# A change to a kernel

A Trainium2 kernel in Tile. Each change is traced through the code before it is run; then its result is given, and at the end why.

## The inputs

From the reference program:

~~~python
D_MODEL = 1024
BATCH = 1
SEQ = 512
DEPTH = 1
HEAD_DIM = 64
ROPE_DIM = HEAD_DIM // 4
ROPE_THETA = 500000.0
NORM_EPS = 1e-6
ATTN_SCALE = HEAD_DIM ** -0.5
NSA_HEADS = 8
NSA_GROUPS = 2
NSA_REP = NSA_HEADS // NSA_GROUPS
CMP_LEN = 32
CMP_STRIDE = 16
CMP_HIDDEN = 256
SEL_BLOCK = 64
SEL_TOPN = 8
WINDOW = 512
WIN_QBLOCK = 128
NSA_QCHUNK = 64
MOBA_HEADS = 8
MOBA_BLOCK = 256
MOBA_TOPK = 3
MOBA_QCHUNK = 16
PAD_MULT = 256
D_FF = ((-(-8 * D_MODEL // 3)) + 255) // 256 * 256
PLE_DIM = 256
IN_SPLITS = ((NSA_HEADS * HEAD_DIM,) + (NSA_GROUPS * HEAD_DIM,) * 6 + (3 * NSA_HEADS,)
             + (MOBA_HEADS * HEAD_DIM,) * 3 + (D_MODEL, D_MODEL))
IN_COLS = sum(IN_SPLITS)
IN_CUTS = tuple(int(c) for c in np.cumsum(IN_SPLITS)[:-1])
kernel_name = 'hybrid_nsa_moba_swiglu_ple'
_drawn_inputs = setup_inputs
def setup_inputs(seed: int = 0) -> dict:
    key = jax.random.key(seed)
    ks = jax.random.split(key, 25)
    def normal(k, shape, scale):
        return jax.random.normal(k, shape, jnp.float32) * scale
    def gain(k, n):
        return 1.0 + 0.1 * jax.random.normal(k, (DEPTH, n), jnp.float32)
    L, dh = DEPTH, HEAD_DIM
    nsa_w, moba_w = NSA_HEADS * dh, MOBA_HEADS * dh
    return {
        'x': normal(ks[0], (BATCH, SEQ, D_MODEL), 1.0),
        'p': normal(ks[1], (DEPTH, BATCH, SEQ, PLE_DIM), 1.0),
        'positions': jnp.tile(jnp.arange(SEQ, dtype=jnp.int32)[None, :], (BATCH, 1)),
        'g_mix': gain(ks[2], D_MODEL),
        'w_in': normal(ks[3], (L, D_MODEL, IN_COLS), D_MODEL ** -0.5),
        'nsa_q_gain': gain(ks[4], dh),
        'nsa_kc_gain': gain(ks[5], dh),
        'nsa_ks_gain': gain(ks[6], dh),
        'nsa_kw_gain': gain(ks[7], dh),
        'nsa_pe_k': normal(ks[8], (L, CMP_LEN, dh), 0.1),
        'nsa_pe_v': normal(ks[9], (L, CMP_LEN, dh), 0.1),
        'nsa_ck_w1': normal(ks[10], (L, CMP_LEN * dh, CMP_HIDDEN), (CMP_LEN * dh) ** -0.5),
        'nsa_ck_w2': normal(ks[11], (L, CMP_HIDDEN, dh), CMP_HIDDEN ** -0.5),
        'nsa_cv_w1': normal(ks[12], (L, CMP_LEN * dh, CMP_HIDDEN), (CMP_LEN * dh) ** -0.5),
        'nsa_cv_w2': normal(ks[13], (L, CMP_HIDDEN, dh), CMP_HIDDEN ** -0.5),
        'moba_q_gain': gain(ks[14], dh),
        'moba_k_gain': gain(ks[15], dh),
        'w_up_nsa': normal(ks[16], (L, nsa_w, D_MODEL), nsa_w ** -0.5),
        'w_up_moba': normal(ks[17], (L, moba_w, D_MODEL), moba_w ** -0.5),
        'w_out': normal(ks[18], (L, D_MODEL, D_MODEL), D_MODEL ** -0.5),
        'g_ffn': gain(ks[19], D_MODEL),
        'w_ffn_in': normal(ks[20], (L, D_MODEL, 2 * D_FF), D_MODEL ** -0.5),
        'w_ffn_out': normal(ks[21], (L, D_FF, D_MODEL), D_FF ** -0.5),
        'g_ple': gain(ks[22], D_MODEL),
        'w_ple_gate': normal(ks[23], (L, D_MODEL, D_MODEL), D_MODEL ** -0.5),
        'w_ple_proj': normal(ks[24], (L, PLE_DIM, D_MODEL), PLE_DIM ** -0.5),
    }
def setup_inputs(seed=0):
    import zlib
    import numpy as np
    out = dict(_drawn_inputs(seed))
    spreads = {}
    factors = {'nsa_q_gain': 7.878,
     'nsa_kc_gain': 8.0,
     'nsa_ks_gain': 8.0,
     'nsa_kw_gain': 8.0,
     'nsa_pe_k': 8.0,
     'nsa_pe_v': 4.021,
     'moba_q_gain': 7.311,
     'moba_k_gain': 7.804,
     'g_ple': 3.466}
    for name, (base, spread) in spreads.items():
        noise = np.random.default_rng([zlib.crc32(name.encode()), seed]).standard_normal(out[name].shape)
        drawn = base * np.exp(spread * noise) if base else spread * noise
        out[name] = __import__('jax').numpy.asarray(drawn.astype(out[name].dtype))
    for name, factor in factors.items():
        out[name] = (out[name] * factor).astype(out[name].dtype)
    return out
~~~

## The kernel

This version passes the check below. Parts that the changes do not touch are left out, as marked.

~~~python
from contextlib import ExitStack, nullcontext
import numpy as np
import concourse.bass as bass
import concourse.tile as tile
from concourse import mybir
from concourse._compat import with_exitstack
from concourse.masks import make_identity
F32 = mybir.dt.float32
F32R = mybir.dt.float32r
I32 = mybir.dt.int32
AF = mybir.ActivationFunctionType
OP = mybir.AluOpType
AX = mybir.AxisListType
PSUM = bass.MemoryType.PSUM
S = 512
D = 1024
KT = D // 128
QT = S // 128
DH = 64
DFF = 2816
NF = DFF // 128
HF = NF // 2
FQ = HF * 512
NP = NF // 2
IQ = NP * 1024
I_SUMS = [(i * 2048, min(IQ, (i + 1) * 2048)) for i in range(6)]
I_NAMES = ("g11", "g12", "s1", "s2", "s3", "s4", "g22")
I_SRC = dict(s2=("s1", "g11"), s4=("s2", "g12"))
PG_ORDER = ("p11", "p12", "ps1", "ps2", "ps3", "ps4", "p22")
W_ORDER = ("w11", "ws1", "ws4", "ws2", "ws3", "w12", "w22")
IN_ORDER = [(nm, p) for nms, ps_ in ((("g11", "g12"), (0, 1)), (("s1",), (0, 1)), (("s2", "s3", "s4", "g22"), (0, 1))) for p in ps_ for nm in nms]
IN_ORDER += [(nm, p) for p in range(2, NP) for nm in ("g11", "s1", "s2", "g12", "s3", "s4", "g22")]
F_ORDER = ("f11", "f12", "fs2", "fs1", "fs3", "fs4", "f22")
EPS = 1e-6
NCMP = 32
CH = 256
BIG = 1.0e30
WARM = 10
BIG_BUFS = 33
FILL_RATE = (0.95, 0.65, 80)
BEFORE_UM = 3
SCALE = "vvva"
INV_FREQ = [float.fromhex(v) for v in (
    "0x1.0000000000000p+0", "0x1.8d275e0000000p-3", "0x1.3411900000000p-5", "0x1.ddee9c0000000p-8",
    "0x1.72ba440000000p-10", "0x1.1f91f00000000p-12", "0x1.be21880000000p-15", "0x1.5a0f4e0000000p-17")]
def split_two_pi():
    from fractions import Fraction
    rest = Fraction(6283185307179586476925286766559, 10 ** 30)
    parts = []
    for _ in range(6):
        e = 0
        while rest * 2 ** e < 32:
            e += 1
        q = int(rest * 2 ** e)
        parts.append(float(Fraction(q, 2 ** e)))
        rest -= Fraction(q, 2 ** e)
    return parts
class Weights:
    def __init__(self, nc, tc, pool, units):
        self.nc, self.tc, self.pool, self.units = nc, tc, pool, units
        self.last = None
        self.raw, self.done, self.kept = {}, {}, {}
        self.n_raw = self.n_split = self.n_get = 0
        self.depth = 2
    def load(self, upto):
        while self.n_raw < min(upto, len(self.units)):
            i = self.n_raw
            self.n_raw += 1
            key, src, n, how = self.unit(i)
            if src is None:
                continue
            make = self.other if how.get("apart") else self.raw_tile
            t = make(f"wr{i}")
            for a, b in self.pieces(i, n):
                with self.tc.issue_after(self.last) if self.last else nullcontext():
                    self.last = self.nc.sync.dma_start(t[:, a:b], src[:, a:b]).ins
            self.raw[i] = t
    def unit(self, i):
        u = self.units[i]
        return u if len(u) == 4 else (*u, {})
    def raw_tile(self, name):
        return self.pool.tile([128, 1024], F32, name=name, tag="wr", bufs=3)
    def half_tiles(self, i):
        return [self.pool.tile([128, 1024], F32R, name=f"w{x}{i}", tag=f"w{x}", bufs=4) for x in "hl"]
    def pieces(self, i, n):
        return [(0, n // 2), (n // 2, n)] if i == 0 else [(0, n)]
    def parts(self):
        i = self.n_split
        self.load(i + 1)
        self.n_split += 1
        key, src, n, how = self.unit(i)
        if src is None:
            t, more = (self.kept.pop(k) for k in how["sum"])
            self.nc.vector.tensor_tensor(t[:, :n], t[:, :n], more[:, :n], op=OP.add)
        else:
            t = self.raw.pop(i)
        if how.get("keep"):
            self.kept[key] = t
        h, l = how["tiles"](i) if "tiles" in how else self.half_tiles(i)
        self.done[i] = (h, l)
        for a, b in self.pieces(i, n):
# ... lines 102 to 104 left out
    def split(self, upto):
        while self.n_split < min(upto, len(self.units)):
            run(self.parts())
    def ahead(self):
        self.split(self.n_get + 2)
    def get(self, key):
        i = self.n_get
        assert self.units[i][0] == key, (self.units[i][0], key)
        self.n_get += 1
        self.split(i + self.depth)
        self.load(i + 6)
        return self.done.pop(i)
def run(gen):
    for _ in gen:
        pass
def weave(main, side, ratio=1.0, later=None, turn=0):
    acc, alive = 0.0, True
    for n, _ in enumerate(main):
        acc += ratio if later is None or n < turn else later
        while acc >= 1.0 and alive:
            acc -= 1.0
            try:
# ... lines 127 to 132 left out
def delay(gen, n):
    for _ in range(n):
        yield
    yield from gen
def chain(*gens):
    for g in gens:
        yield from g
def ordered(pattern, **gens):
    for c in pattern:
        if c != ".":
            next(gens[c], None)
        yield
    for g in gens.values():
        run(g)
def steps(gen, n):
    for _ in range(n):
        next(gen, None)
class Slabs:
    def __init__(self, make, name, dt=F32R):
        self.make, self.name, self.dt, self.tiles = make, name, dt, {}
    def tile(self, i):
        if i not in self.tiles:
            self.tiles[i] = self.make(f"{self.name}{i}", self.dt)
        return self.tiles[i]
    def __getitem__(self, k):
        return self.tile(k // 2)[:, k % 2, :]
@with_exitstack
def hybrid_kernel(ctx: ExitStack, tc: tile.TileContext, a, out):
    nc = tc.nc
    cp = ctx.enter_context(tc.tile_pool(name="cp", bufs=1))
    big = ctx.enter_context(tc.tile_pool(name="big", bufs=BIG_BUFS))
    wp = ctx.enter_context(tc.tile_pool(name="wp", bufs=3))
    pp = ctx.enter_context(tc.tile_pool(name="pp", bufs=3))
    sp = ctx.enter_context(tc.tile_pool(name="sp", bufs=5))
    ps = ctx.enter_context(tc.tile_pool(name="ps", bufs=1, space=PSUM))
    dp = ctx.enter_context(tc.tile_pool(name="dp", bufs=1, space=bass.MemoryType.DRAM))
    V, A, G, T = nc.vector, nc.scalar, nc.gpsimd, nc.tensor
    fs = {nm: dp.tile([128, FQ], F32, name=nm) for nm in ("fs1", "fs2", "fs3", "fs4")}
    gs = {nm: dp.tile([128, IQ], F32, name=nm) for nm in ("gs1", "gs3")}
    gs.update({nm: dp.tile([128, 2112], F32, name=nm)[:, :2048] for nm in ("gs2", "gs4")})
    wsd = {nm: dp.tile([128, 2112], F32, name=nm)[:, :2048] for nm in ("ws1", "ws2", "ws3", "ws4")}
    pgd = {nm: dp.tile([128, 2112], F32, name=nm)[:, :2048] for nm in ("ps1", "ps2", "ps3", "ps4")}
    ppd = [dp.tile([128, 512], F32, name=f"ppd{i}") for i in range(QT)]
    def t4(name, dt=F32R):
        return big.tile([128, 2, 512], dt, name=name, tag="t4")
    def flat(t):
        return t.rearrange("p a b -> p (a b)")
    def slabs(name, dt=F32R):
        return Slabs(t4, name, dt)
    def t2(name, dt=F32):
        return sp.tile([128, 512], dt, name=name, tag="t2", bufs=6)
    def t5(name, dt=F32):
        return pp.tile([128, 1280], dt, name=name, tag="t5")
    def bank(name, tag, dt=F32):
        return ps.tile([128, 512], dt, name=name, tag=tag, bufs=2)
    def four(name, tags):
        return [bank(f"{name}{t}", tags[t // 2]) for t in range(QT)]
    def small(name, shape, dt=F32, bufs=2):
        return sp.tile(shape, dt, name=name, tag=name.rstrip("0123456789_"), bufs=bufs)
    def mixed(*names):
        for i in range(4):
            for nm in names:
                yield (nm, i), a[nm][i], {"cb": 512, "cc": 560}.get(nm, 1024), dict(apart=nm in ("k1","cb","v1","cc"))
    in_big = dict(tiles=lambda i: [flat(t4(f"w{x}{i}")) for x in "hl"])
    units = [*mixed("qm")]
    units += [(("kvc", i), a["kvc"][i], 1024) for i in range(2)]
    units += [*mixed("km", "k1"), *mixed("cb"), *mixed("v1", "qn"), *mixed("cc"), *mixed("vm")]
    units += [(("ga", i), a["ga"][i], 1024) for i in (*range(8, 16), *range(BEFORE_UM))]
    units += [(("um", i), a["um"][i], 1024) for i in range(4)]
    units += [(("ga", i), a["ga"][i], 1024) for i in range(BEFORE_UM, 8)]
    units += [(("un", i), a["un"][i], 1024) for i in range(4)]
    for nm in W_ORDER:
        src = wsd[nm] if nm in wsd else a[nm]
        units += [((nm, i), src[:, i * 1024:i * 1024 + 1024], 1024, dict(in_big if nm in ("w11", "ws1") else {}, apart=i == 1)) for i in range(2)]
    units.append((("pj", 0), a["pj"][0], 1024))
    for nm, p in IN_ORDER:
        if nm in I_SRC and p > 1:
            units.append(((nm, p), None, 1024, dict(sum=[(k, p) for k in I_SRC[nm]], keep=nm == "s2")))
        else:
            src = a[nm] if nm[0] == "g" else gs["g" + nm]
            how = dict(keep=nm in ("g11", "s1", "g12"), apart=nm in ("s1", "g12")) if p > 1 else dict(apart=p == 1)
            units.append(((nm, p), src[:, p * 1024:(p + 1) * 1024], 1024, how))
    for nm in F_ORDER:
        src = fs[nm] if nm in fs else a[nm]
        for i in range(6):
            n = 1024 if i < 5 else FQ - 5120
            units.append(((nm, i), src[:, i * 1024:i * 1024 + n], n, dict(apart=i % 2 == 1)))
    for nm in PG_ORDER:
        src = pgd[nm] if nm in pgd else a[nm]
        if nm == "ps1":
            units.append((("pj", 1), a["pj"][1], 1024))
        units += [((nm, i), src[:, i * 1024:i * 1024 + 1024], 1024, dict(in_big if nm in ("p11", "p12") else {}, apart=i == 1)) for i in range(2)]
    W = Weights(nc, tc, wp, units)
    W.other = lambda name: t5(name)[:, :1024]
    warm = cp.tile([128, 1], F32, name="warm")
    V.memset(warm, 0.0)
    A.activation(warm, warm, AF.Sin)
    gv = cp.tile([128, 3, KT], F32, name="gv")
    A.dma_start(gv, a["gv"])
    pos_i = cp.tile([128, 5], I32, name="pos_i")
# ... lines 233 to 235 left out
    def norm_split(src, gain, h, l):
        return (A.activation(h, src, AF.Copy, scale=gain).ins,
                V.scalar_tensor_tensor(l, src, gain, h.bitcast(F32), op0=OP.mult, op1=OP.subtract).ins)
    ssum = cp.tile([128, 512], F32, name="ssum")
    def add_square(src, first):
        if first:
            A.activation(ssum, src, AF.Square)
        else:
            q = t2("sqx")
            A.activation(q, src, AF.Square)
            G.tensor_tensor(ssum, ssum, q, op=OP.add)
    ones = cp.tile([128, 128], F32, name="ones")
    V.memset(ones, 1.0)
    wb = bank("warm", "v")
    for _ in range(WARM):
        T.matmul(wb[:, 0:128], ones, ones, start=True, stop=True)
# ... lines 252 to 263 left out
    sq = cp.tile([128, QT], F32, name="sq")
# ... lines 265 to 267 left out
    hg = cp.tile([128, 6, 16], F32, name="hg")
    nc.sync.dma_start(hg, a["hg"].rearrange("(o h) d -> o h d", o=1).broadcast_to([128, 6, 16]))
    kg = cp.tile([128, 6], F32, name="kg")
    nc.sync.dma_start(kg[0:64], a["hgT"])
    pe = cp.tile([128, 2, 16], F32, name="pe")
    nc.sync.dma_start(pe, a["pe"])
    ident = cp.tile([128, 128], F32, name="ident")
    make_identity(nc, ident)
    identr = cp.tile([128, 128], F32R, name="identr")
    V.tensor_copy(identr, ident)
    pos_sum = cp.tile([64, 64], F32, name="pos_sum")
    V.tensor_copy(pos_sum, ident[0:64, 0:64])
    G.affine_select(pos_sum, pos_sum, pattern=[[0, 64]], base=-31, channel_multiplier=1,
                    compare_op=OP.not_equal, fill=1.0)
    half_neg = cp.tile([128, 32], F32, name="half_neg")
    V.memset(half_neg, -0.5)
    big_mask = cp.tile([128, 512], F32, name="big_mask")
    G.memset(big_mask, 0.0)
    G.affine_select(big_mask[:, 384:512], big_mask[:, 384:512], pattern=[[-1, 128]], base=0,
                    channel_multiplier=1, compare_op=OP.is_ge, fill=BIG)
    cmp_one = cp.tile([128, 1, NCMP], F32, name="cmp_one")
    cmp_big = cp.tile([128, QT, NCMP], F32, name="cmp_big")
    G.memset(cmp_one, 1.0)
    G.memset(cmp_big, 0.0)
    for t, f in ((cmp_one, 0.0), (cmp_big, BIG)):
        G.affine_select(t, t, pattern=[[128, t.shape[1]], [-16, NCMP]], base=-31, channel_multiplier=1,
                        compare_op=OP.is_ge, fill=f)
    cs2 = cp.tile([128, 5, 16], F32, name="cs2")
    sn2 = cp.tile([128, 5, 16], F32, name="sn2")
    def rope_tables():
# ... lines 298 to 311 left out
        pi = 3.1415925
        V.tensor_scalar(ang, ang, pi, -pi, op0=OP.min, op1=OP.max)
        ab = small("rb_", [128, 5, 8], bufs=1)
        V.scalar_tensor_tensor(ab, ang, -1.0, ang, op0=OP.mult, op1=OP.max)
# ... lines 316 to 320 left out
    def rms_stats(name, tags="ss", sums=None):
# ... lines 322 to 327 left out
        rn = cp.tile([128, QT], F32, name=name + "rn")
        G.tensor_tensor(rn, ms, half_neg[:, :QT], op=OP.pow)
        rhn = cp.tile([128, QT], F32, name=name + "rh")
# ... lines 331 to 336 left out
        rb = cp.tile([128, 512], F32, name="rb", tag="rb", bufs=1)
        V.tensor_copy(rb, c)
        return rb, rn, rhn
    def natural(nm, n, banks):
        for u in range(4):
            wh, wl = W.get((nm, u))
# ... lines 343 to 354 left out
    def tmm(o, wh, wl, j, h, l, start, stop):
        sl = slice(j * 128, (j + 1) * 128)
        with tc.issue_after(anchors[-1]) if anchors else nullcontext():
            T.matmul(o, wh[:, sl], h, start=start, stop=False)
            T.matmul(o, wh[:, sl], l, start=False, stop=False)
            T.matmul(o, wl[:, sl], h, start=False, stop=stop)
    def ttile(key, o):
        wh, wl = W.get(key)
        for kt in range(KT):
            tmm(o, wh, wl, kt, xh[kt], xl[kt], kt == 0, kt == KT - 1)
            yield
# ... lines 366 to 391 left out
        def rope(g, t0):
            m = g.shape[1]
            e4 = g[p].rearrange("p k (h d) -> p k h d", d=DH)
            w = t2("rope")[p]
            ra = w[:, 0:m * nh * 16].rearrange("p (k h d) -> p k h d", k=m, d=16)
            rc = w[:, 256:256 + m * nh * 16].rearrange("p (k h d) -> p k h d", k=m, d=16)
            tb = lambda t: t.unsqueeze(2).to_broadcast([np_, m, nh, t.shape[2]])
            G.tensor_tensor(ra, e4[:, :, :, 0:16], tb(ct[p, t0:t0 + m]), op=OP.mult)
            G.tensor_tensor(rc[:, :, :, 0:8], e4[:, :, :, 8:16], tb(st[p, t0:t0 + m, 0:8]), op=OP.mult)
            G.tensor_tensor(rc[:, :, :, 8:16], e4[:, :, :, 0:8], tb(st[p, t0:t0 + m, 8:16]), op=OP.mult)
            marks.append(G.tensor_tensor(e4[:, :, :, 0:16], ra, rc, op=OP.add).ins)
# ... lines 403 to 409 left out
    def split_turned(src, hl, gain):
        g = None if gain is None else gain[src[1]]
        x, hi, lo = src[0], hl[src[1]], hl[slice(64, 128) if src[1].start == 0 else slice(0, 64)]
        if g is None:
            A.activation(hi, x, AF.Copy)
            V.tensor_sub(lo, x, hi.bitcast(F32))
        else:
            A.activation(hi, x, AF.Copy, scale=g)
            V.scalar_tensor_tensor(lo, x, g, hi.bitcast(F32), op0=OP.mult, op1=OP.subtract)
    def turned(parts, tag, dst, gain):
        b = bank("tb", tag)
        for t, x in enumerate(parts):
            T.transpose(b[:, tts(t)], x, ident)
        for i in range(2):
            half = slice(64 * i, 64 * i + 64)
            split_turned((b[half], half), dst[:, i], gain)
    swaps = {}
    def swap(src, name, queue):
        if name not in swaps:
            t = swaps[name] = t4("k2" + name)
            queue.dma_start(t[0:64].bitcast(F32), src[64:128].bitcast(F32))
            queue.dma_start(t[64:128].bitcast(F32), src[0:64].bitcast(F32))
    def put_v(src, rn, dst):
        v = src.rearrange("p (h d) -> p h d", d=DH)
        A.activation(dst[:, :, 0:DH], v, AF.Copy, scale=rn)
        V.scalar_tensor_tensor(dst[:, :, DH:128], v, rn, dst[:, :, 0:DH].bitcast(F32), op0=OP.mult, op1=OP.subtract)
    def norm_heads(nm, banks, tables):
        W.ahead()
        es = [t4(f"{nm}e{i}", F32) for i in range(2)]
        return es, head_norm(banks, 8, 128, es, rn0, 0, tables)
    def finish(rest):
        for f in rest:
            f()
            yield
    def heads(es, dst, tags, gain):
        for n in range(4):
            turned([es[t // 2][:, t % 2, n * 128:(n + 1) * 128] for t in range(QT)], tags[n % len(tags)], dst.tile(n), gain)
            yield
# ... lines 448 to 459 left out
    r20 = cp.tile([128, QT], F32, name="r20")
# ... lines 461 to 464 left out
    def gain_tables(i, t0=0, n=QT):
        c, s = (cp.tile([128, n, 16], F32, name=f"g{x}{i}") for x in "cs")
        for o, t, j in ((c, cs2, 0), (s[:, :, 0:8], sn2[:, :, 0:8], 8), (s[:, :, 8:16], sn2[:, :, 8:16], 0)):
            w = o.shape[2]
            G.tensor_tensor(o, t[:, t0:t0 + n], hg[:, i, j:j + w].unsqueeze(1).to_broadcast([128, n, w]), op=OP.mult)
        tables[i] = c, s
    gain_tables(4)
    run(nat)
    QM, KM, QN = slabs("QM"), slabs("KM"), slabs("QN")
# ... lines 474 to 477 left out
    XX = {}
    pes = cp.tile([128, 2, 2, 16], F32R, name="pes")
# ... lines 480 to 509 left out
    GT = slabs("GT", F32)
    def gates(i0, i1, tag="a"):
        for i in range(i0, i1):
            o = bank("ga", tag)
            yield from ttile(("ga", i), o)
            z = GT[i]
            V.tensor_tensor(z, o, rb0, op=OP.mult)
            A.activation(z, z, AF.Tanh)
    KN = [t4(f"KN{i}") for i in range(2)]
    VNt = [t4(f"VN{i}") for i in range(2)]
    VN = [flat(t).rearrange("p (k g d) -> p k g d", k=QT, g=2) for t in VNt]
    ginv = cp.tile([128, QT, 24], F32, name="ginv")
    def kv_chunk(banks, i, gi, tag):
        W.ahead()
        for tt in range(QT):
# ... lines 525 to 535 left out
        def rest():
            split = head_norm([raw[:, tt] for tt in range(QT)], 2, 128, [e], rn0, 0, tables[gi])[0]
            yield
            split()
            yield
            turned([e[:, tt] for tt in range(QT)], tag, KN[i], kg[:, gi:gi + 1])
            yield
# ... lines 543 to 559 left out
    KC = cp.tile([128, 2, 64], F32R, name="KC")
    KCv = KC.rearrange("p g (e c) -> p g e c", e=2)
    VC = flat(t4("VC")).rearrange("p (h d) -> p h d", d=128)
    MI = flat(t4("MI"))
# ... lines 564 to 613 left out
    PC = {}
# ... lines 615 to 652 left out
    def beside(nat, ahead, after, side, wait):
        side = delay(side, wait)
        for u in range(4):
            steps(ahead, 2 + u // 3)
            for _ in range(4):
                next(nat)
                next(side, None)
            steps(after, 2)
        run(chain(nat, after))
        return side
    def transfer(dst, src, **kw):
        with tc.issue_after(marks[-1]):
            G.dma_start(dst, src, **kw)
    def wo_sums():
        for dst, base in (("ws1", "w21"), ("ws2", "w11"), ("ws3", "w21"), ("ws4", "w12")):
            transfer(wsd[dst], a[base])
            yield
        for dst, more in (("ws1", "w22"), ("ws3", "w11"), ("ws2", "ws1"), ("ws4", "ws2")):
            transfer(wsd[dst], wsd[more] if more in wsd else a[more], accum_op=OP.add)
            yield
# ... lines 673 to 691 left out
    for i in range(2):
        swap(KM.tile(i), f"M{i}", nc.sync)
    kn = kv_chunk(cc_b, 1, 3, "a")
    side = ordered("khkhchch.c......kss.ss.ss.s.s", c=cmp_kv(1, "v", "a"), h=qn_h, k=kn, s=cmp_scores())
    def finish_head(pv, h, dst, ybuf):
        tmp = t2("yt")
        A.activation(tmp[0:64], pv[64:128], AF.Copy)
        if h % 2 == 0:
            ybuf[0] = t2("yf")
        y = ybuf[0]
        V.tensor_tensor(y[64 * (h % 2):64 * (h % 2) + 64], pv[0:64], tmp[0:64], op=OP.add)
        if h % 2:
            A.activation(dst[0][h // 2], y, AF.Copy)
            V.tensor_sub(dst[1][h // 2], y, dst[0][h // 2].bitcast(F32))
    mark = cp.tile([128, 24], F32, name="mark")
    P_OFF = [0, 128, 384, 768]
    def attention(jobs):
# ... lines 709 to 758 left out
        def apply(job, st, kb):
            if job["first"] and kb == 0:
                pv[0] = bank("pv", "v")
            o = pv[0][:, kb * 128:]
            cols = slice(st["off", kb], st["off", kb] + S - kb * 128)
            T.matmul(o, job["v"](kb), st.pop(("ph", kb))[:, cols], start=job["first"] and kb == 0, stop=False)
            if kb == 2 and job["last"] and job["cmp"] is not None:
                vc, pc = job["cmp"][0], PC[job["cmp"][1]]
                T.matmul(pv[0], vc, pc[:, 0, :], start=False, stop=False)
                T.matmul(pv[0], vc, pc[:, 1, :], start=False, stop=False)
            T.matmul(o, job["v"](kb), st.pop(("pl", kb))[:, cols], start=False, stop=job["last"] and kb == 2)
        def last_apply(x):
            apply(*x, 2)
            if x[0]["last"]:
                finish_head(pv[0], x[0]["h"], x[0]["dst"], ybuf)
        for i in range(len(jobs) + 2):
            cur = None
            if i < len(jobs):
# ... lines 777 to 779 left out
                k1, k2 = jobs[i]["k"]()
                cur = (jobs[i], {"p": t5("p"), "k1": k1, "k2": k2, "m": small("am_", [128, QT]),
                                 "s": small("as_", [128, QT])})
                score(*cur, (3,))
# ... lines 784 to 809 left out
    YM, YN = [slabs("YMh"), slabs("YMl")], [slabs("YNh"), slabs("YNl")]
    def k_of(src, name, j):
        return lambda: swap(src(), name, A), lambda: (src()[:, j, :], swaps[name][:, j, :])
    jobs = []
    for h in range(8):
        i, hh = divmod(h, 4)
        prep, k = k_of(lambda h=h: KM.tile(h // 2), f"M{h // 2}", h % 2)
        jobs.append(dict(h=h, first=True, last=True, q=QM[h], prep=prep, k=k, dst=YM, gate=None, cmp=None,
                         v=lambda kb, i=i, hh=hh: VM[i][kb // 2][:, kb % 2, hh]))
    for h in range(8):
        g = h // 4
        for kind in range(2):
            prep, k = k_of(lambda kind=kind: KN[kind], f"N{kind}", g)
            jobs.append(dict(h=h, first=kind == 0, last=kind == 1, q=QN[h], prep=prep, k=k, dst=YN,
                             gate=ginv[:, :, 3 * h + 1 + kind], cmp=(VC[:, h, :], g),
                             v=lambda kb, kind=kind, g=g: VN[kind][:, kb, g, :]))
    def up(nm, Y, done):
        for i in range(4):
            wh, wl = W.get((nm, i))
            os = []
            for j in range(2):
                o = bank(nm + "o", "a")
                os.append(o)
                for kt in range(4):
                    tmm(o, wh, wl, j * 4 + kt, Y[0][kt], Y[1][kt], kt == 0, kt == 3)
                    yield
                done(2 * i + j, o)
    def up_moba_done(o, b):
        t = GT[8 + o]
        V.scalar_tensor_tensor(t, t, 1.0, b, op0=OP.add, op1=OP.mult)
    VMt = [[t4(f"VM{i}{k}") for k in range(2)] for i in range(2)]
    VM = [[flat(VMt[i][k]).rearrange("p (k h d) -> p k h d", k=2, d=128) for k in range(2)] for i in range(2)]
# ... lines 842 to 849 left out
            for i in range(2):
                put_v(vm_b[tt][:, i * 256:(i + 1) * 256], rn0[:, tt:tt + 1], VM[i][tt // 2][:, tt % 2])
    run(nat)
    def in_sums():
        for i, (c0, c1) in enumerate(I_SUMS):
            c = slice(c0, c1)
            for dst in ("gs1", "gs3"):
                transfer(gs[dst][:, c], a["g21"][:, c])
                yield
            for dst, more in (("gs1", "g22"), ("gs3", "g11")):
                transfer(gs[dst][:, c], a[more][:, c], accum_op=OP.add)
                yield
            if i < 2:
                next(wo_side)
                yield
            if i == 0:
                for dst, base, more in (("gs2", "g11", "gs1"), ("gs4", "g12", "gs2")):
                    transfer(gs[dst], a[base][:, c])
                    yield
                    transfer(gs[dst], gs[more][:, c], accum_op=OP.add)
                    yield
        for dst, base in PG_SUMS:
            transfer(pgd[dst], a[base])
            yield
    PG_SUMS = (("ps1", "p21"), ("ps3", "p21"), ("ps2", "p11"), ("ps4", "p12"))
    def pg_more():
        for dst, more in (("ps1", "p22"), ("ps3", "p11"), ("ps2", "ps1"), ("ps4", "ps2")):
            transfer(pgd[dst], pgd[more] if more in pgd else a[more], accum_op=OP.add)
            yield
    def out_sums():
        parts = [slice(i * HF * 128, (i + 1) * HF * 128) for i in range(4)]
        for dst, base in (("fs1", "f21"), ("fs2", "f11"), ("fs3", "f21"), ("fs4", "f12")):
            for c in parts:
                transfer(fs[dst][:, c], a[base][:, c])
                yield
        for dst, more in (("fs1", "f22"), ("fs2", "fs1"), ("fs3", "f11"), ("fs4", "fs2")):
            for c in parts:
                transfer(fs[dst][:, c], (fs[more] if more in fs else a[more])[:, c], accum_op=OP.add)
                yield
    fill = chain(gates(8, 16), gates(0, BEFORE_UM), up("um", YM, up_moba_done), gates(BEFORE_UM, 8))
# ... lines 890 to 893 left out
    def up_nsa_done(o, b):
        ta, tb = GT[o], GT[8 + o]
        V.scalar_tensor_tensor(ta, ta, 1.0, b, op0=OP.add, op1=OP.mult)
        (V if o > 5 else G).tensor_tensor(ta, ta, tb, op=OP.add)
    def m_block(k, c):
        return [GT.tile(2 * k + i)[:, :, 256 - 256 * c:512 - 256 * c] for i in range(2)]
    def halves(t):
        t4_ = t.rearrange("p (k n) -> p k n", k=4)
        return [t4_[:, 0:2], t4_[:, 2:4]]
    mo = {}
    def split_m(nm, src):
        h, l = mo[nm] = [flat(t4(f"m{nm}{x}")) for x in "hl"]
        if isinstance(src, list):
            for x, xh_, xl_ in zip(src, halves(h), halves(l)):
                A.activation(xh_, x, AF.Copy)
                V.tensor_sub(xl_, x, xh_.bitcast(F32))
        else:
            A.activation(h, src, AF.Copy)
            V.tensor_sub(l, src, h.bitcast(F32))
    for i in range(4):
        wh, wl = W.get(("un", i))
        os = [bank("uno", "ab"[j]) for j in range(2)]
        for kts in ((range(3), range(3, 4)) if i == 0 else (range(4),)):
            for j in range(2):
# ... lines 918 to 932 left out
    def ple_load(i):
        pin = t4(f"pin{i}", F32)
        A.dma_start(pin, a["pT"].rearrange("k p t -> p k t"))
        return pin
    def ple_input(i, pin):
        h, l = t4(f"PIh{i}"), t4(f"PIl{i}")
        A.activation(h, pin, AF.Copy)
        V.tensor_sub(l, pin, h.bitcast(F32))
        return h, l
    seen = set()
    def mm(o, b, sth, stl, mh, ml, stop):
        T.matmul(o, sth, mh, start=b.name not in seen, stop=False, skip_group_check=True)
        seen.add(b.name)
        T.matmul(o, sth, ml, start=False, stop=False, skip_group_check=True)
        return T.matmul(o, stl, mh, start=False, stop=stop, skip_group_check=True).ins
    def normed(c, name):
        ss, rn = (small(f"{nm}_", [128, 2]) for nm in ("xs", "xr"))
        xs = [flat(t4(f"{name}{tt}", F32)) for tt in (2 * c, 2 * c + 1)]
        for i in range(2):
            A.activation(xs[i], X2[2 * c + i], AF.Square, accum_out=ss[:, i:i + 1])
        V.tensor_scalar(ss, ss, 1.0 / D, EPS, op0=OP.mult, op1=OP.add)
        G.tensor_tensor(rn, ss, half_neg[:, :2], op=OP.pow)
        for i in range(2):
            A.activation(xs[i], X2[2 * c + i], AF.Copy, scale=rn[:, i:i + 1])
        return xs
    def turned_x(xs, tag, put, us=range(4)):
        for u in us:
            b = bank("tx", tag)
            for j in range(2):
                for i in range(2):
                    end = T.transpose(b[:, j * 256 + i * 128:j * 256 + i * 128 + 128],
                                      xs[i][:, (2 * u + j) * 128:(2 * u + j) * 128 + 128], ident)
            for j in range(2):
                put(2 * u + j, b[:, j * 256:j * 256 + 256])
        return end.ins
    COPIED = ("ws1", "ws2")
    WX, WY, WZ = ([bank(f"w{t}{i}", t) for i in range(2)] for t in "sva")
    turn_end, adds = [], []
    def block_product(nm, hl, banks, done, between=None, parts=1):
        ws = [W.get((nm, u)) for u in range(2)]
        h, l = hl
        for t in range(2):
            n = 512 // (parts if t else 1)
            for o in range(0, 512, n):
# ... lines 977 to 986 left out
                done(t, slice(o, o + n))
    def wo_product(nm, x, banks, done, between=None, late=False):
        def add(t, _):
            b = banks[t]
            if nm in COPIED:
                b = t2("wk")
                A.activation(b, banks[t], AF.Copy)
            for row, c, scale in done:
                add_x(b, 2 * (1 - c) + t, row, scale, late)
        block_product(nm, mo[x], banks, add, between)
        if not late:
            run_adds()
    def add_x(b, tt, row, scale, late):
        x = X2[tt][:, row * 512:(row + 1) * 512]
        f = lambda: V.scalar_tensor_tensor(x, b, scale, x, op0=OP.mult, op1=OP.add)
        adds.append(f) if late else f()
    def run_adds():
        while adds:
            adds.pop(0)()
# ... lines 1006 to 1010 left out
    for t, x, y in zip(halves(mt2), m11, m12):
        V.scalar_tensor_tensor(t, x, -1.0, y, op0=OP.mult, op1=OP.subtract)
    split_m("t2", mt2)
    wo_product("w11", "11", WX, [(0, 0, 0.5)], late=True)
    split_m("t3", m12)
# ... lines 1016 to 1020 left out
    split_m("t4", m21)
    wo_product("ws2", "t2", WX, [(0, 1, 0.5)])
    PI = ple_input(0, ple_load(0))
    wo_product("ws3", "t3", WX, [(1, 1, -0.5)])
    B = [[None, None] for k in range(2)]
    op = {}
    def split_x(nm, src):
        h, l = op[nm] = [flat(t4(f"x{nm}{x}")) for x in "hl"]
        A.activation(h, src, AF.Copy)
        V.tensor_sub(l, src, h.bitcast(F32))
    def put_b(blocks, name, gain, c):
        def put(kt, src):
            if kt % 4 == 0:
                blocks[kt // 4][c] = flat(t4(f"{name}{kt // 4}{c}", F32))
            o, g = blocks[kt // 4][c][:, kt % 4 * 256:kt % 4 * 256 + 256], gv[:, gain, kt:kt + 1]
            if gain == 1 and c == 0 and kt % 2:
                V.tensor_scalar(o, src, g, None, op0=OP.mult)
            else:
                A.activation(o, src, AF.Copy, scale=g)
        return put
    xs = [normed(0, "xs"), None]
    wo_product("w12", "21", WY, [(0, 0, 0.5)])
    def turn(i, us):
        with tc.issue_after(turn_end.pop()):
            turn_end.append(turned_x(xs[i], "b", put_b(B, "B", 1, i), us))
    wo_product("w22", "t4", WX, [(1, 0, -0.5)], (0, lambda: turn(0, (0, 1))))
    xs[1] = normed(1, "xs")
    turn(0, (2, 3))
    split_x("11", B[0][0])
    split_x("21", B[1][0])
    def pj_tile(n, w, tt, b):
        for kt in range(2):
            mh, ml = (x[:, kt * 512:(kt + 1) * 512] for x in w)
            with tc.issue_after(turn_end.pop()) if turn_end else nullcontext():
                end = mm(b, b, *(x[:, kt, tts(tt)] for x in PI), mh, ml, kt == 1)
        return end
    wpj = W.get(("pj", 0))
    for tt in range(QT):
        b = bank("pjb", "va"[tt % 2])
        turn_end.append(pj_tile(0, wpj, tt, b))
        t = t2("pps")
        V.tensor_copy(t, b)
        G.dma_start(ppd[tt], t)
    def x_sums(B, p=""):
        t1x, t2x = (flat(t4(f"x{p}{nm}", F32)) for nm in ("t1", "t2"))
        V.tensor_tensor(t1x, B[0][0], B[0][1], op=OP.subtract)
        split_x(p + "t1", t1x)
        if p:
            split_x(p + "22", B[1][1])
        V.tensor_tensor(B[0][1], B[1][1], B[0][1], op=OP.subtract)
        V.scalar_tensor_tensor(t2x, B[0][0], -1.0, B[0][1], op0=OP.mult, op1=OP.subtract)
        split_x(p + "t2", t2x)
        split_x(p + "t3", B[0][1])
        if not p:
            split_x("22", B[1][1])
        V.scalar_tensor_tensor(B[1][0], t2x, -1.0, B[1][0], op0=OP.mult, op1=OP.subtract)
        split_x(p + "t4", B[1][0])
    HB = {}
    def hb(c, j):
        if (c, j) not in HB:
            HB[c, j] = flat(t4(f"H{c}{j}", F32))
        return HB[c, j]
    cols = lambda j: slice(0, 1024 if j < 2 else (HF - 8) * 256)
    ops = {nm: [] for nm in F_ORDER}
    def split_op(nm, src):
        j = len(ops[nm])
        h, l = (flat(t4(f"{nm}{x}{j}")) for x in "hl")
        c = cols(j)
        A.activation(h[:, c], src[:, c], AF.Copy)
        V.tensor_sub(l[:, c], src[:, c], h[:, c].bitcast(F32))
        ops[nm].append((h, l))
    def in_product(key, p, b, nm):
        w = W.get((key, p))
        h, l = op[nm]
        for q in range(2):
            for kt in range(4):
                wh, wl = (x[:, (q * 4 + kt) * 128:(q * 4 + kt) * 128 + 128] for x in w)
                xh, xl = (x[:, kt * 256:kt * 256 + 256] for x in (h, l))
                o = b[:, q * 256:q * 256 + 256]
                with tc.issue_after(turn_end.pop()) if turn_end else nullcontext():
                    T.matmul(o, wh, xh, start=b.name not in seen, stop=False, skip_group_check=True)
                seen.add(b.name)
                T.matmul(o, wh, xl, start=False, stop=False, skip_group_check=True)
                end = T.matmul(o, wl, xh, start=False, stop=kt == 3, skip_group_check=True).ins
        return end
    def copied(b, name):
        t = t2(name)
        A.activation(t, b, AF.Copy)
        return t
    def gated(g, b):
        th = t2("th")
        V.tensor_tensor(g, g, b, op=OP.add)
        A.activation(th, g, AF.Tanh, scale=0.5)
        V.scalar_tensor_tensor(g, th, 1.0, g, op0=OP.add, op1=OP.mult)
        return g
    def put_h(c, p, z, u):
        if p == 5:
            for q in range(2):
                V.tensor_tensor(hb(f"{q + 1}{c}", 2)[:, 512:768], z[:, q * 256:q * 256 + 256], u[:, q * 256:q * 256 + 256], op=OP.mult)
        else:
            r, kt = divmod(2 * (p if p < 5 else p - 6), 10)
            r = p // 6
            V.tensor_tensor(hb(f"{r + 1}{c}", kt // 4)[:, kt % 4 * 256:kt % 4 * 256 + 512], z, u, op=OP.mult)
    sums = chain(out_sums(), pg_more())
    mark2 = cp.tile([128, NP], F32, name="mark2")
    half = dict(zip(I_NAMES, "11 21 t1 t2 t3 22 t4".split()))
    banks, kept = {}, {}
    for i, (nm, p) in enumerate(IN_ORDER):
        if nm == "g11":
            banks[p] = [bank("fx", "s"), None, None]
        X = banks[p][0]
        if nm in ("g12", "s1"):
            j = 1 if nm == "g12" else 2
            banks[p][j] = bank("f" + "xyz"[j], "sva"[j])
        Y, Z = banks[p][1:]
        end = in_product(nm, p, dict(g12=Y, s1=Z, s4=Z).get(nm, X), half[nm])
        if i < 4:
            turn_end.append(end)
        if i in (0, 1):
            turn(1, (2 * i, 2 * i + 1))
        if i == 1:
            x_sums(B)
        if nm in ("g11", "s1", "s2"):
            kept[nm, p] = copied(Z if nm == "s1" else X, "k" + nm)
        elif nm == "g12":
            kept["gl", p] = gated(kept["g11", p], Y)
        elif nm == "s3":
            uh = kept["s1", p]
            V.tensor_tensor(uh, X, uh, op=OP.add)
        elif nm == "s4":
            gh = gated(kept["s2", p], Z)
            put_h(2, p, gh, uh)
        elif nm == "g22":
            put_h(1, p, kept["gl", p], X)
            marks.append(G.tensor_copy(mark2[:, p:p + 1], gh[:, 0:1]).ins)
            steps(sums, 4)
            if p == 8:
                split_op("f11", hb("11", 0))
    for j in (1, 2):
# ... lines 1160 to 1164 left out
    def first(j):
        c = cols(j)
        b11, b12, b22 = (hb(nm, j)[:, c] for nm in ("11", "12", "22"))
        T1[j], T2[j] = (flat(t4(f"T{x}{j}", F32)) for x in "12")
        V.tensor_tensor(T1[j][:, c], b11, b12, op=OP.subtract)
        V.tensor_tensor(b12, b22, b12, op=OP.subtract)
        V.scalar_tensor_tensor(T2[j][:, c], b11, -1.0, b12, op0=OP.mult, op1=OP.subtract)
        split_op("fs2", T2[j])
    def last(j):
        b21 = hb("21", j)[:, cols(j)]
        V.scalar_tensor_tensor(b21, T2[j][:, cols(j)], -1.0, b21, op0=OP.mult, op1=OP.subtract)
    prepare = [lambda j=j: first(j) for j in range(3)]
    prepare += [lambda j=j: split_op("fs1", T1[j]) for j in range(3)]
    prepare += [lambda j=j: split_op("fs3", hb("12", j)) for j in range(3)]
    prepare += [lambda j=j: split_op("fs4", hb("22", j)) for j in range(3)]
    prepare += [lambda: None] * 5
    prepare += [lambda j=j: last(j) for j in range(3)]
    prepare += [lambda j=j: split_op("f22", hb("21", j)) for j in range(3)]
    FX, FY, FZ = ([bank(f"f{t}{i}", t) for i in range(2)] for t in "sva")
    def product(nm, banks, beside=()):
        beside = list(beside)
        for u in range(6):
            w = W.get((nm, u))
            if u > 2 and beside:
                beside.pop(0)()
            if u and prepare:
                prepare.pop(0)()
            for j in range(2 if u < 5 else 1):
                kt = 2 * u + j
                mh, ml = (x[:, j * 512:(j + 1) * 512] for x in w)
                for t in range(2):
                    h, l = (x[:, kt % 4 * 256 + t * 128:kt % 4 * 256 + t * 128 + 128] for x in ops[nm][kt // 4])
                    mm(banks[t], banks[t], h, l, mh, ml, kt == HF - 1)
    def add_to(row, c, banks, scale):
        for t in range(2):
            x = X2[2 * c + t][:, row * 512:(row + 1) * 512]
            V.scalar_tensor_tensor(x, banks[t], scale, x, op0=OP.mult, op1=OP.add)
    product("f11", FX)
    add_to(0, 0, FX, -0.5)
# ... lines 1204 to 1212 left out
    PI = ple_input(1, pin)
# ... lines 1214 to 1217 left out
    def turn_x3(us):
        turned_x(x3, "b", put_b(D3, "D", 2, 0), us)
        split_x(f"p{us[0] // 2 + 1}1", D3[us[0] // 2][0])
    last = W.n_get + 10
    product("f22", FX, [lambda: (W.split(last - 2), turn_x3((0, 1))), lambda: (turn_x3((2, 3)), W.split(last))])
    add_to(1, 0, FX, 0.5)
    x3 = normed(0, "x3s")
    PP = [flat(t4(f"PP{tt}", F32)) for tt in range(QT)]
    for tt in (2, 3, 0, 1):
        nc.sync.dma_start(PP[tt][:, 0:512], ppd[tt])
    PX, PY = ([bank(f"p{t}{i}", t) for i in range(2)] for t in "vs")
    kept = {}
    def keep(nm, banks):
        t4_ = kept[nm] = t4(nm, F32)
        return lambda t, _: A.activation(t4_[:, t, :], banks[t], AF.Copy)
    def gate(row, c, src, sign):
        def f(t, s_):
            tt = 2 * (1 - c) + t
            z, y = t2("pz"), t2("po")
            o = slice(row * 512 + s_.start, row * 512 + s_.stop)
            A.activation(z[:, s_], src(t)[:, s_], AF.Tanh, scale=0.5 * sign)
            V.scalar_tensor_tensor(z[:, s_], z[:, s_], 1.0, PP[tt][:, o], op0=OP.add, op1=OP.mult)
            V.scalar_tensor_tensor(y[:, s_], z[:, s_], 0.5, X2[tt][:, o], op0=OP.mult, op1=OP.add)
            nc.sync.dma_start(out[tts(tt), o], y[:, s_])
        return f
    gates_ = []
    def run_gates():
        while gates_:
            gates_.pop(0)()
    def joined(nm, banks, row, c, sign):
        def f(t, s_):
            x = kept[nm][:, t, :]
            V.tensor_tensor(x, x, banks[t], op=OP.add)
            gates_.append(lambda: gate(row, c, lambda t: kept[nm][:, t, :], sign)(t, s_))
        return f
    def turn_last(us):
        with tc.issue_after(turn_end.pop()):
            turn_end.append(turned_x(x3, "b", put_b(D3, "D", 2, 1), us))
# ... lines 1256 to 1264 left out
    PZ = [bank(f"pa{i}", "a") for i in range(2)]
# ... lines 1266 to 1273 left out
def layout(i):
    f = lambda t: np.ascontiguousarray(t)
    c = f
    def nat(w):
        n = w.shape[1]
        return f(w.reshape(4, 2, 128, n).transpose(0, 2, 1, 3).reshape(4, 128, 2 * n))
    def tra(w):
        k, m = w.shape
        return f(w.reshape(k // 128, 128, m // 128, 128).transpose(2, 1, 0, 3).reshape(m // 128, 128, k))
    def grp(t, n):
        m, p, k = t.shape
        return f(t.reshape(m // n, n, p, k).transpose(0, 2, 1, 3).reshape(m // n, p, n * k))
# ... lines 1286 to 1294 left out
    pos5 = np.concatenate([pos.reshape(QT, 128).T, np.tile(pos[cend], 4)[:, None]], axis=1)
    hg = np.concatenate([i[n] for n in ("nsa_q_gain", "nsa_kc_gain", "nsa_ks_gain", "nsa_kw_gain",
                                        "moba_q_gain", "moba_k_gain")], axis=0)
    def pet(p):
        return p[0].reshape(16, 2, DH).transpose(1, 2, 0).reshape(128, 16)
# ... lines 1300 to 1327 left out
def kernel(**inputs):
    import concourse.bacc as bacc
    from concourse.bass_utils import run_bass_kernel_spmd
    arrays = layout({k: np.asarray(v) for k, v in inputs.items()})
    nc = bacc.Bacc("TRN2", target_bir_lowering=False, num_devices=1, dynamic_dma_scratch_size=1024)
    args = {k: nc.dram_tensor(k, v.shape, mybir.dt.from_np(v.dtype), kind="ExternalInput").ap()
            for k, v in arrays.items()}
    out = nc.dram_tensor("out", (S, D), F32, kind="ExternalOutput").ap()
    with tile.TileContext(nc, schedule_with_timeline_sim=True) as tc:
        hybrid_kernel(tc, args, out)
    r = run_bass_kernel_spmd(nc, [arrays], core_ids=[0])
    return np.asarray(r.results[0]["out"]).reshape(1, S, D)
~~~

## The check

Each version is built for the chip and then run in the instruction-level simulator with its race detector on. The run must end, and the outputs must be finite and agree with the reference within bounds. A version can fail by a data race, a semaphore race, a deadlock, NaN or inf, wrong values, a read of memory that it has not written, or a refusal by the build. The simulator fills memory that was never written with NaN and refuses most reads of bytes that still belong to an earlier tile. Tile gives a tile its slot at its first write; tiles of one tag take their slots in the order in which the code first writes them, while other ready work may be reordered; a deadlock over slots is found when the kernel is built.

## Change 1, to the kernel above

~~~diff
--- before.py
+++ after.py
@@ -28,8 +28,11 @@
 I_SRC = dict(s2=("s1", "g11"), s4=("s2", "g12"))
 PG_ORDER = ("p11", "p12", "ps1", "ps2", "ps3", "ps4", "p22")
 W_ORDER = ("w11", "ws1", "ws4", "ws2", "ws3", "w12", "w22")
-IN_ORDER = [(nm, p) for nms, ps_ in ((("g11", "g12"), (0, 1)), (("s1",), (0, 1)), (("s2", "s3", "s4", "g22"), (0, 1))) for p in ps_ for nm in nms]
-IN_ORDER += [(nm, p) for p in range(2, NP) for nm in ("g11", "s1", "s2", "g12", "s3", "s4", "g22")]
+EARLY = 3
+IN_ORDER = [(nm, p) for p in range(EARLY) for nm in ("g11", "g12")] + [("s1", 0), ("s1", 1)]
+IN_ORDER += [(nm, p) for p in range(2) for nm in ("s2", "s3", "s4", "g22")]
+IN_ORDER += [(nm, 2) for nm in ("s1", "s2", "s3", "s4", "g22")]
+IN_ORDER += [(nm, p) for p in range(EARLY, NP) for nm in ("g11", "s1", "s2", "g12", "s3", "s4", "g22")]
 F_ORDER = ("f11", "f12", "fs2", "fs1", "fs3", "fs4", "f22")
 EPS = 1e-6
 NCMP = 32
@@ -169,7 +172,7 @@
     V, A, G, T = nc.vector, nc.scalar, nc.gpsimd, nc.tensor
     fs = {nm: dp.tile([128, FQ], F32, name=nm) for nm in ("fs1", "fs2", "fs3", "fs4")}
     gs = {nm: dp.tile([128, IQ], F32, name=nm) for nm in ("gs1", "gs3")}
-    gs.update({nm: dp.tile([128, 2112], F32, name=nm)[:, :2048] for nm in ("gs2", "gs4")})
+    gs.update({nm: dp.tile([128, EARLY * 1024 + 64], F32, name=nm)[:, :EARLY * 1024] for nm in ("gs2", "gs4")})
     wsd = {nm: dp.tile([128, 2112], F32, name=nm)[:, :2048] for nm in ("ws1", "ws2", "ws3", "ws4")}
     pgd = {nm: dp.tile([128, 2112], F32, name=nm)[:, :2048] for nm in ("ps1", "ps2", "ps3", "ps4")}
     ppd = [dp.tile([128, 512], F32, name=f"ppd{i}") for i in range(QT)]
@@ -206,11 +209,11 @@
         units += [((nm, i), src[:, i * 1024:i * 1024 + 1024], 1024, dict(in_big if nm in ("w11", "ws1") else {}, apart=i == 1)) for i in range(2)]
     units.append((("pj", 0), a["pj"][0], 1024))
     for nm, p in IN_ORDER:
-        if nm in I_SRC and p > 1:
+        if nm in I_SRC and p >= EARLY:
             units.append(((nm, p), None, 1024, dict(sum=[(k, p) for k in I_SRC[nm]], keep=nm == "s2")))
         else:
             src = a[nm] if nm[0] == "g" else gs["g" + nm]
-            how = dict(keep=nm in ("g11", "s1", "g12"), apart=nm in ("s1", "g12")) if p > 1 else dict(apart=p == 1)
+            how = dict(keep=nm in ("g11", "s1", "g12"), apart=nm in ("s1", "g12")) if p >= EARLY else dict(apart=p == 1)
             units.append(((nm, p), src[:, p * 1024:(p + 1) * 1024], 1024, how))
     for nm in F_ORDER:
         src = fs[nm] if nm in fs else a[nm]
@@ -862,11 +865,12 @@
             if i < 2:
                 next(wo_side)
                 yield
-            if i == 0:
+            if i < 2:
+                c = slice(c0, min(c1, EARLY * 1024))
                 for dst, base, more in (("gs2", "g11", "gs1"), ("gs4", "g12", "gs2")):
-                    transfer(gs[dst], a[base][:, c])
+                    transfer(gs[dst][:, c], a[base][:, c])
                     yield
-                    transfer(gs[dst], gs[more][:, c], accum_op=OP.add)
+                    transfer(gs[dst][:, c], gs[more][:, c], accum_op=OP.add)
                     yield
         for dst, base in PG_SUMS:
             transfer(pgd[dst], a[base])
@@ -1103,8 +1107,8 @@
                 T.matmul(o, wh, xl, start=False, stop=False, skip_group_check=True)
                 end = T.matmul(o, wl, xh, start=False, stop=kt == 3, skip_group_check=True).ins
         return end
-    def copied(b, name):
-        t = t2(name)
+    def copied(b, name, make=t2):
+        t = make(name)
         A.activation(t, b, AF.Copy)
         return t
     def gated(g, b):
@@ -1127,7 +1131,7 @@
     banks, kept = {}, {}
     for i, (nm, p) in enumerate(IN_ORDER):
         if nm == "g11":
-            banks[p] = [bank("fx", "s"), None, None]
+            banks[p] = [bank("fx", "b" if p == 2 else "s"), None, None]
         X = banks[p][0]
         if nm in ("g12", "s1"):
             j = 1 if nm == "g12" else 2
@@ -1141,7 +1145,7 @@
         if i == 1:
             x_sums(B)
         if nm in ("g11", "s1", "s2"):
-            kept[nm, p] = copied(Z if nm == "s1" else X, "k" + nm)
+            kept[nm, p] = copied(Z if nm == "s1" else X, "k" + nm, (lambda n: t5(n)[:, :512]) if (nm, p) == ("g11", 2) else t2)
         elif nm == "g12":
             kept["gl", p] = gated(kept["g11", p], Y)
         elif nm == "s3":
~~~

### Trace

1. Diff, hunk by hunk.
   - `EARLY = 3` and `IN_ORDER`: trips are now g11,g12 for p=0,1,2 (i=0..5), s1 for 0,1 (6,7), s2,s3,s4,g22 for p=0 (8–11) and p=1 (12–15), then s1..g22 for p=2 (16–20), then seven per p from 3 (21 on).
   - `gs2`/`gs4`: DRAM tiles [128, 3136], used to 3072.
   - Units: p=2 loads all seven operands, with no `sum`, `keep` or `apart`.
   - `in_sums`: column sums for i=0 and i=1, c clipped at 3072.
   - `copied` gains `make`.
   - The X bank of p=2 takes tag "b".
   - The copy of (g11, 2) goes to a `t5` slice [128, 512].

2. DRAM sums. i=0: c0=0, c1=2048, c=0:2048. i=1: c0=2048, c1=4096, c=2048:3072. For i=1 the loops over `("gs1","gs3")` use the full 2048:4096 before `c` is rebound, so they lose no columns. Both sides of `transfer(gs[dst][:, c], a[base][:, c])` are 1024 wide, then `gs2 += gs1`, `gs4 = g12 + gs2`. Those are the identities in `I_SRC`: s2 = s1+g11, s4 = s2+g12. Unit (s2,2) reads `gs2[:, 2048:3072]`, exactly the new chunk.

3. Are copy, accumulate and load ordered? The Trainium skill's DMA page says an accumulate beside another access to the same bytes loses writes unless the earlier completion is awaited. All accesses go through tracked `dp` tiles, so Tile places those waits. The accumulate stays on `G.dma_start`, the engine that page requires for it.

4. Step count of the generator. Before: 6×4 + 2 + 4 + 4 = 34 yields; now 38. Would the last four, the `PG_SUMS` copies, be cut off? The lines that advance `in_sums` are not printed (partly in `weave`, and lines 890–893), so whether a fixed count drains it cannot be settled. `next(wo_side)` still happens twice, as before. This stays open as a risk, without a printed line that makes it a fault.

5. Weight order. `get` asserts the unit key against the requested key; both units and the product loop walk the same `IN_ORDER`. For p=3: g11 (21) keep, s1 (22) keep, s2 (23) sums the kept s1 and g11, g12 (24) keep, s4 (26) sums the kept s2 and g12. All tests use `p >= EARLY` consistently, so no p=2 key is sought in `kept`.

6. PSUM. Four printed tags, s, v, a and b, of 2 banks each fill the 8 banks.
   - s: X0 at i=0, X1 at i=2. X3 at i=21 needs X0, last read at `put_h(1, 0, ...)`, i=11.
   - b: `turn(1, (0, 1))` and `turn(1, (2, 3))` at i=0,1 write their "tx" tiles before X2 at i=4; those are evacuated by `put_b`. No printed use of b falls in i=4..20, and X2's last read is g22 at i=20.
   - v: Y0 (i=1), Y1 (i=3), Y2 (i=5). Y2 takes Y0's slot after `V.tensor_tensor(g, g, b, op=OP.add)` of i=1; nothing else reads Y0.
   - a: Z0 (6), Z1 (7), Z2 (16). Z0's last read is `gated(kept["s2", p], Z)` at i=10.
   No cycle appears.

7. Accumulation in X2. g11 starts it through `b.name not in seen`; s2, s3, g22 add. Between, only other banks get a start. The skill's PSUM page confines a start's clearing to its own bank and the quadrants written, so X0 and X1 starts do not touch X2. The second half (columns 256–511) starts with cleared bits and overwrites.

8. t2, 6 slots. Around i=10 live: gl0, gl1, ks1_0, ks1_1, ks2_0 and `th`: six. gl2 in t2 would make seven; the change puts it in t5, which closes that. At i=5 the live ones are gl0, gl1, `th`. At p=2, ks1_2, ks2_2 and `th` follow the release of earlier ones.

9. t5, 3 slots, one of them held by gl2 from i=4 to i=20. Raw loads in t5: k=2, 3, 7, 12–15, then 22, 24. `load(i + 6)` reaches k+5, `split(i + self.depth)` reaches k+1.
   - At get 4, units 2 and 3 are split already; 7 holds one slot, so gl2 gets one.
   - 7 is split at get 6. Loads 12, 13 (gets 7, 8) take two slots; load 14 (get 9) waits for split 12 at get 11.
   - Does split 12 need anything behind load 14 on the sync queue? No: its raw was loaded earlier, and its half tiles need a slot that an earlier matmul frees, its operands also loaded earlier.
   - Load 15 similarly waits for split 13.
   - 22 and 24 are requested at gets 17 and 19 and take the two free slots; both are kept until split 26. The next t5 load is 29, at get 24, after gl2's last read at i=20.
   So there are stalls, but no cycle.

10. wr, 3 slots: k=16..21 are six consecutive raws. Load 19 waits for split 16, load 20 for 17, 21 for 18; each of those depends only on earlier loads. k=21 is held to split 23, leaving two for 25 and 27.

11. New operand: `t5(n)[:, :512]` is an F32 SBUF slice of 128×512. ACT writes all of it before `gated` reads it, and `put_h(1, 2, ...)` takes the `else` branch with matching widths (r=0, kt=4: `hb("11", 1)[:, 0:512]`). `uh` and `gh` are set within the same p, since s1 for p=2 only fills `kept` and s3 reassigns `uh`. `x_sums(B)` at i=1 precedes s1 at 6. Only the `turn_end` pop at i=4 shifts to another first matmul, guarded by `if turn_end`.

12. SBUF pools do not grow; only DRAM does. The order of `hb` first writes stays p=0,1,2.

13. Weighing: the riskiest new access is gl2, held in one of three t5 slots beside the weight loads; it closes because `self.split(i + self.depth)` frees each raw from earlier loads alone. The residue is the unprinted driver of the longer `in_sums`, where a fixed count would leave `PG_SUMS` undone and give NaN. The printed lines forecast a pass.

Verdict before the run: it passes the check (chance of passing: 79 in 100).

### Result

The version passed the check.

## Why change 1 passed

A near version deadlocked:

~~~text
DeadlockException: Deadlock detected!
Tile th_5073 (needed by I-5075, InstActivation from kernel.py::1117) is waiting for a slot of tag 't2' of pool 'sp' (bufs=6); all of that tag's slots are held by kg11_4700, kg11_4809, kg11_4877, ks1_4945, ks1_4978, ks2_5010.
Tile wh93_5344 (needed by I-5346, InstActivation from kernel.py::105) is waiting for a slot of tag 'wh' of pool 'wp' (bufs=4); all of that tag's slots are held by wh86_5116, wh88_5179, wh91_5283, wh92_5315.
Tile wr100_5454 (needed by I-5455, InstDMACopy from kernel.py::79) is waiting for a slot of tag 'wr' of pool 'wp' (bufs=3); all of that tag's slots are held by wr93_5218, wr94_5255, wr98_5384.
[cut]
~~~

From that version to this one:

~~~diff
--- before.py
+++ after.py
@@ -1108,6 +1108,6 @@
                 end = T.matmul(o, wl, xh, start=False, stop=kt == 3, skip_group_check=True).ins
         return end
-    def copied(b, name):
-        t = t2(name)
+    def copied(b, name, make=t2):
+        t = make(name)
         A.activation(t, b, AF.Copy)
         return t
@@ -1146,5 +1146,5 @@
             x_sums(B)
         if nm in ("g11", "s1", "s2"):
-            kept[nm, p] = copied(Z if nm == "s1" else X, "k" + nm)
+            kept[nm, p] = copied(Z if nm == "s1" else X, "k" + nm, (lambda n: t5(n)[:, :512]) if (nm, p) == ("g11", 2) else t2)
         elif nm == "g12":
             kept["gl", p] = gated(kept["g11", p], Y)
~~~

The change runs g11 and g12 for p=2 before any s2, so three gated tiles are alive when the first `gated(kept["s2", p], Z)` runs at (s4, 0). The place most likely to break is tag t2 with `bufs=6`.

At that trip p=0 and p=1 hold a kg11 and a ks1 each, and ks2 for p=0 is the fifth tile. `th = t2("th")` takes the sixth slot. The third kg11 is kept out by `(lambda n: t5(n)[:, :512]) if (nm, p) == ("g11", 2) else t2`.

The near version lacked that line. Its message lists exactly kg11 three times, ks1 twice and ks2 once, with th waiting. ks1 and ks2 of p=0 are read by `put_h(2, p, gh, uh)`, which needs `gh` and so th. The first kg11 is read later, in `put_h(1, p, kept["gl", p], X)`; it likely stays held because the hb tile of `put_h(2, ...)` must be first-written before its own. The waits on wh93 and wr100 likely follow from that stall.

The rule is that the live tiles of a tag, counted together with the next one when that one is needed to free them, may not exceed its bufs; it comes from the code and the message. The near version produced no program.

On a chip. No chip run of this version is shown, and a pass in the simulator leaves that open.

The trace in hindsight. The forecast was right. Step 8 decided it: "gl2 in t2 would make seven", and the near message lists those same six holders with th as the seventh. Step 9's t5 count recounts correctly: gl2 holds one of three slots from i=4 to i=20, and loads 14 and 15 wait for splits 12 and 13.



Step 4 rested on left-out lines for the driver of the longer `in_sums` (34 yields before, 38 now); the pass settles that doubt for this kernel. Step 9 also leaned on `parts`, which is partly left out, and on `depth` staying 2. The pass shows no slot deadlock there.

To carry over. When a loop is reordered so that more results stay live at once, count the live tiles of each tag at the tightest trip, including the temporary needed to release them, and compare with bufs. If a tile is moved to another tag, repeat the count there together with the loads that share it.
